# A change to a kernel

A Trainium2 kernel in raw Bass. Each change is traced through the code before it is run; then its result is given, and at the end why.

## The inputs

From the reference program:

~~~python
D_MODEL = 1024
BATCH = 1
SEQ = 512
DEPTH = 2
BRANCH_WIDTH = D_MODEL // 2
N_BRANCH = 3
POOL_WINDOWS = (2, 4, 8, 16)
POOL_GROUPS = len(POOL_WINDOWS)
POOL_WIDTH = BRANCH_WIDTH
POOL_GROUP_DIM = POOL_WIDTH // POOL_GROUPS
DA_HEAD_DIM = 64
DA_WIDTH = BRANCH_WIDTH
DA_HEADS = DA_WIDTH // (2 * DA_HEAD_DIM)
Q_BLOCK = 128
REL_BUCKETS = 32
REL_MAX_DIST = 128
RW_WIDTH = BRANCH_WIDTH
RW_HEAD_DIM = 64
RW_HEADS = RW_WIDTH // RW_HEAD_DIM
DECAY_RANK = 64
ICLR_RANK = 64
GATE_RANK = 128
RW_LOW = 2 * DECAY_RANK + 2 * ICLR_RANK + GATE_RANK
RW_SHIFT_WIDTH = 3 * RW_WIDTH + RW_LOW
RW_SPLITS = [RW_WIDTH, 2 * RW_WIDTH, 3 * RW_WIDTH,
             3 * RW_WIDTH + 2 * DECAY_RANK, 3 * RW_WIDTH + 2 * DECAY_RANK + 2 * ICLR_RANK]
GN_EPS = 64e-5
IN_SPLITS = [POOL_WIDTH, POOL_WIDTH + DA_WIDTH, POOL_WIDTH + 2 * DA_WIDTH,
             POOL_WIDTH + 3 * DA_WIDTH, POOL_WIDTH + 3 * DA_WIDTH + RW_SHIFT_WIDTH]
D_FF = 4 * D_MODEL
LN_EPS = 1e-5
CHUNK = 64
def setup_inputs(seed=0):
    out = dict(first_inputs(seed))
    for name, value in second_inputs(seed + 1).items():
        if name != "x":
            out[name + "_2"] = value
    return out
def setup_inputs(seed=0):
    import zlib
    import numpy as np
    out = dict(_drawn_inputs(seed))
    spreads = {}
    factors = {'ln0_b': 3.257,
     'pool_scale': 7.962,
     'da_lambda': 3.238,
     'da_subln_g': 8.0,
     'rw_w2': 8.0,
     'rw_a0': 8.0,
     'rw_a2': 2.734,
     'rw_k_k': 8.0,
     'rw_k_a': 8.0,
     'rw_r_k': 2.992,
     'rw_gn_g': 8.0,
     'rw_gn_b': 8.0,
     'b_gate': 8.0,
     'ln1_b': 3.347,
     'ln2_b': 3.345,
     'g_mix_2': 8.0,
     'b_in_2': 6.667,
     'qn_a_2': 8.0,
     'kn_a_2': 8.0,
     'qn_b_2': 8.0,
     'kn_b_2': 8.0,
     'rel_bias_2': 8.0,
     'g_ffn_2': 6.36}
    for name, (base, spread) in spreads.items():
        noise = np.random.default_rng([zlib.crc32(name.encode()), seed]).standard_normal(out[name].shape)
        drawn = base * np.exp(spread * noise) if base else spread * noise
        out[name] = jnp.asarray(drawn.astype(out[name].dtype))
    for name, factor in factors.items():
        out[name] = (out[name] * factor).astype(out[name].dtype)
    return out
~~~

## The kernel

This version passes the check below. Parts that the changes do not touch are left out, as marked.

~~~python
from contextlib import ExitStack
import math
import numpy as np
import concourse.bass as bass
from concourse import mybir
F32 = mybir.dt.float32
I32 = mybir.dt.int32
F32R = mybir.dt.float32r
ALU = mybir.AluOpType
ACT = mybir.ActivationFunctionType
AX = mybir.AxisListType
P = 128
S = 512
D = 1024
L = 2
TT = S // P
DT = D // P
RING = 2
UNIT = 4096
MODS = 6 * DT
MOD_SLOTS = 4
EARLY_GATES = 6
ALPHA = (2.0 * L) ** 0.25
LN_EPS = 1e-5
KAPPA = math.exp(-0.5)
GN_EPS = 64e-5
ROOT_GUESS = float(0x5f3759df)
POOL_WINDOWS = (2, 4, 8, 16)
PAD = 8
DH = 4
CH = 64
NC = S // CH
PAIRS = 4
GROUPS = 2 * PAIRS
AHEAD = 3
NSMALL = 1160
LEVELS = (2, 4, 8, 16, 32)
OFFSET = 12
AHEAD_BEATS = 7
UP_PIECE = 75
GU_PIECE = 56
HEAD = 4
ZT = 15
Z_ORDER = (4, 5, 6, 7, 12, 13, 14, 0, 1, 2, 3, 8, 9, 10, 11)
# ... lines 45 to 47 left out
TOPK = 128
TOP_STEPS = TOPK // 8 + 2
TOP_EARLY = 4
HQ = 8
NEG = -1.0e30
TAKEN = -3.0e38
EPS2 = 1e-6
INDEX_SCALE = (64 ** -0.5) * (8 ** -0.5)
UNITS1 = 35
UNITS2 = 31
X_LO = 27504
W_HI = X_LO + 4096
ARENA = W_HI + 4096 + 1000
UNITS = L * (UNITS1 + UNITS2)
def columns(spec):
    at, out = 0, {}
    for name, n in spec:
        out[name] = (at, at + n)
        at += n
    return out, at
CONST, NCONST = columns([
# ... lines 69 to 79 left out
def constants():
    c = np.zeros((P, NCONST), np.float32)
    def put(name, a):
        c[:a.shape[0], CONST[name][0]:CONST[name][0] + a.shape[1]] = a
# ... lines 84 to 95 left out
    put("level0", np.vstack([np.hstack([low(m) | one for m in LEVELS])] * 2))
    put("level1", np.vstack([np.hstack([low(m).T | one for m in LEVELS])] * 2))
    put("keep", np.ones((P, 1)) * (np.arange(S) % CH != 0))
    edges = []
    for side in (np.arange(PAD), np.arange(S - PAD, S)):
        for w in POOL_WINDOWS:
            hi, lo = np.minimum(side + w - w // 2, S), np.maximum(side - w // 2, 0)
            edges.append(1.0 / (hi - lo))
    put("edge", np.ones((P, 1)) * np.concatenate(edges)[None])
    theta = np.float32(500000.0) ** (-np.arange(0, 16, 2, dtype=np.float32) / np.float32(16))
    put("freq", np.ones((P, 1)) * theta[None].astype(np.float32))
    return c
def rel_buckets():
    rel = np.arange(-(S - 1), S)
    n = np.abs(rel)
    starts = [8, 12, 16, 23, 32, 46, 64, 91]
    large = 7 + sum((n >= s).astype(int) for s in starts)
    return np.where(rel > 0, 16, 0) + np.where(n < 8, n, np.minimum(large, 15))
def beats_of(g):
    j, d = g // 2, g % 2
    b0, b1 = ((0, 1), (2, 3))[d]
    turned = [("v_rows", j, (6,))] if d == 0 else []
    out = [[("prep", g, (b0, b1))], [], [("prep_w", g, ())], [], [("prep_a", g, ())], [], [("prep_b", g, ()), ("prep_ar", g, ())],
           [("gram", g, 0, (b0, b1))], [("gram", g, 1, (b0, b1)), ("unit", g, ())], [("turned", g, 0, (6,))] + turned,
           [("x0", g, (b0,)), ("turned", g, 1, (b1,))], [("turned", g, 2, (6,))]]
    for n in range(len(LEVELS)):
        last = n == len(LEVELS) - 1
        banks_a, banks_x, banks_t = (b0,), (b0,) if n else (6,), (b0,) if n == 0 or last else (6,)
        out += [[("inv_a", g, n, banks_a)] + ([("r0", g, (6,))] if last else []),
                ([] if last else [("inv_x", g, n, banks_x)]) + [("inv_t", g, n, banks_t)]]
    out += [[("wu", g, (b0, b1))], [("mq", g, (b0, b1))], [("oo", g, ())]]
    out += [[("link", g, i, (4 + i % 2,) if i < NC - 1 else ())] for i in range(NC)]
    if g == GROUPS - 1:
        out[-2].append(("ring_back", ()))
    if d:
        out[-1].append(("y_out", j, (7,)))
    return out
def steps_first(layer):
    out = []
    def add(name, *args, banks=()):
        out.append((name, args, banks))
    flip = 0
    add("pack_load")
    if layer == 0:
# ... lines 140 to 160 left out
    def project_one(name, i):
        nonlocal flip
        add(name, i, banks=((1, 5, 2, 6)[i] if i < HEAD else flip % 2,))
        flip += 1
    def project(name, n):
        for i in range(n):
            project_one(name, i)
# ... lines 168 to 268 left out
        last = tt == TT - 1
# ... lines 270 to 299 left out
        def of(*what):
            names = {"split": lambda n: ("split", (n,)), "qa": lambda n: ("qa_tile", (n,)), "out": lambda n: ("rows_out", ("qa", n))}
            return [names.get(name, lambda n: (name, (0, n)))(n) for name, n in what]
# ... lines 303 to 318 left out
def totals(steps, uses):
    times, banks = {}, [0] * 8
    for name, args in steps:
        times[name] = times.get(name, 0) + 1
    for which in uses.values():
        for b in which[0]:
            if b != "power":
                banks[b] += 1
    return times, banks, sum("power" in which[0] for which in uses.values())
def out_steps(add):
    add("out_open", 0, banks=(0, 1, 2, 3))
    for i in range(4):
        add("out", 0, i)
    add("out_open", 1, banks=(4, 5, 6, 7))
def down_steps(add, tiles):
    add("down_open", banks=tuple(range(8)))
    for m in range(tiles):
        if m == tiles // 2:
            add("next", 1)
        if m + AHEAD < tiles:
            add("hid_split", m + AHEAD)
        if m < (tiles - 1) // 4 * 4:
            add("down", m)
def tile_pieces(name, unit, n, args=()):
    return [((name, *args, i), unit + i // 4, DT, (0, DT), (i % 4 * P, i % 4 * P + P), ((name, *args, i), 0)) for i in range(n)]
def row_pieces(name, unit, args=(), width=512):
    return [((name, *args, i), unit, DT, (2 * i, 2 * i + 2), (0, width), None if i < 3 else ((name + "_open", *args), TT - 1))
            for i in range(4)]
def branch_pieces(n, unit):
    return [(("branch", n, 2 * j), unit, 4, (0, 4), (256 * j, 256 * j + 256), (("branch", n, 2 * j + 1), 0)) for j in range(4)]
def down_pieces(unit, tiles):
    last = (tiles - 1) // 4 * 4
    return [(("down", m) if m < last else ("down_last", 0), unit + m // 4, 4, (m % 4, m % 4 + 1), (0, D), None)
            for m in range(tiles)]
def first_pieces():
    out = tile_pieces("z", 0, ZT) + tile_pieces("u", 4, 4) + tile_pieces("q", 5, 4) + tile_pieces("k", 6, 4) + row_pieces("v", 7)
    for n in range(3):
        out += tile_pieces("gate", 8 + 3 * n, DT, (n,)) + branch_pieces(n, 10 + 3 * n)
    out += row_pieces("out", 17, (0,)) + tile_row_pieces(18)
    assert len(out) == UP_PIECE
    return out + tile_pieces("up", 19, FT1) + down_pieces(27, FT1)
def tile_row_pieces(unit):
    return [(("out_tile", 0), unit, DT, (2 * i, 2 * i + 2), (0, 512), (("out_open", 1), TT - 1)) for i in range(4)]
def with_splits(steps, pieces, floors, heads, placed=0):
    at = {(name,) + args: n for n, (name, args, _) in enumerate(steps)}
    first = [at[piece[0]] for piece in pieces]
    before, floor = {}, 0
    if ("split", placed - 1) not in at:
        steps = [("split", (p,), ()) for p in range(placed)] + steps
        at = {(name,) + args: n for n, (name, args, _) in enumerate(steps)}
# ... lines 369 to 374 left out
def number(steps):
    used, out, uses_of = {}, [], {}
    for name, args, banks in steps:
        uses = []
        for b in banks:
            uses.append(used.get(b, 0))
            used[b] = used.get(b, 0) + 1
        out.append((name, args))
        uses_of[(name,) + args] = (banks, uses)
    return out, uses_of
def steps_second():
    out = []
    def add(name, *args, banks=()):
        out.append((name, args, banks))
    def rows_of(name):
        add("rows_open", name, banks=(4, 5, 6, 7))
        for i in range(4):
            add("rows", name, i)
        for tt in range(TT):
            add("rows_out", name, tt)
# ... lines 395 to 404 left out
    def turns_of(name, n, banks=(2, 3)):
        for c in range(n):
            add("rows_T", name, c, banks=(banks[c % len(banks)],))
    rest = [(name, i, tt) for name in ("qb", "kb", "vb") for i in range(4) for tt in range(TT)]
    def more(n):
        for name, i, tt in rest[:n]:
            if (i, tt) == (0, 0):
                add("rows_open", name, banks=(4, 5, 6, 7))
            add(*(("rows", name, i) if tt == 0 else ("rows_more", name, i, tt)))
            if i == 3:
                add("rows_out", name, tt)
            if (i, tt) == (3, TT - 1):
                add("bias", name)
        del rest[:n]
# ... lines 419 to 527 left out
        last = tt == TT - 1
# ... lines 529 to 556 left out
def build(nc, stream, x_in, consts, pack1, ln_rows, edge1, pack2, edge2, pos, c_in, ada, out):
    ctx = ExitStack()
    def sbuf(name, cols, dt=F32, rows=P):
        return ctx.enter_context(nc.sbuf_tensor(name, [rows, cols], dt))
    def placed(name, cols):
        at = -(-nc.sbuf_base // 32) * 32
        return sbuf(name, cols), at
    def float32r_over(name, at, start, cols):
        return nc.alloc_sbuf_tensor_at(name, [P, cols], F32R, offset=at + 4 * start)
# ... lines 566 to 574 left out
    banks_all = ctx.enter_context(nc.psum_tensor("banks", [P, 8 * 512], F32))
    bank = [banks_all[:, 512 * b:512 * b + 512] for b in range(8)]
    def across(b):
        return banks_all[:, 512 * b + 256:512 * b + 768]
    def C(name, rows=P, first=0):
        a, b = CONST[name]
        return const[first:first + rows, a:b]
    def rows_tiles(t):
        return t[:, :].rearrange("p (k s) -> p k s", k=DT)
# ... lines 584 to 586 left out
    def tiny(n):
        small_at[0] += n
        assert small_at[0] <= NSMALL
        return small[:, small_at[0] - n:small_at[0]]
    def sem(name):
        return ctx.enter_context(nc.semaphore(name))
# ... lines 593 to 600 left out
    bank_full = [sem(f"bank{b}_full") for b in range(8)]
    bank_free = [sem(f"bank{b}_free") for b in range(8)]
# ... lines 603 to 609 left out
    def unit_of(ring_, n, k):
        s_ = n % RING
        return ring_[:, s_ * UNIT:(s_ + 1) * UNIT].rearrange("p (k c) -> p k c", k=k)
# ... lines 613 to 621 left out
    merged_lo = sem("merged_lo")
    def pair_product(out_, left, right, start, stop):
        first = nc.tensor.matmul(out_, left[1], right[0], start=start, stop=False)
        low = nc.tensor.matmul(out_, left[0], right[1], start=False, stop=False)
        return first, low, nc.tensor.matmul(out_, left[0], right[0], start=False, stop=stop)
# ... lines 627 to 631 left out
        def __init__(self, eng, before):
            self.eng, self.before = eng, before
        def wait_ge(self, s_, value):
            value += self.before.get(s_.name, 0)
            if value > 0:
                self.eng.wait_ge(s_, value)
        def drain(self):
            return self.eng.drain()
        def dma_start(self, *args, **kw):
            return self.eng.dma_start(*args, **kw)
    class Feed:
        def __init__(self, base, pieces, hid_, tiles, pairs, heads):
            self.base, self.pieces, self.hid, self.tiles, self.pairs = base, pieces, hid_, tiles, pairs
            self.heads = {first + i: (memory, i) for first, memory in heads.items() for i in range(HEAD)}
            self.at = {}
            for p, piece in enumerate(pieces):
                self.at.setdefault(piece[0], p)
            self.down = len(pieces) - tiles
            self.counted = {}
            for p, piece in enumerate(pieces):
                if piece[5] is None:
                    self.counted[p] = len(self.counted) + 1
        def unit(self, p):
            return self.pieces[p][1]
        def raw(self, p, memory=ring):
            _, unit, k, (r0, r1), (c0, c1), _ = self.pieces[p]
            return unit_of(memory, self.base + unit, k)[:, r0:r1, c0:c1]
        def wait_loaded(self, eng, unit):
            eng.wait_ge(slot_loaded[(self.base + unit) % RING], 16 * ((self.base + unit) // RING + 1))
        def hi(self, p):
            _, _, _, (r0, r1), (c0, c1), _ = self.pieces[p]
            memory, at_ = self.heads.get(p, (hi_ring, p % 4))
            a = memory[:, at_ * 1024:at_ * 1024 + (r1 - r0) * (c1 - c0)]
            return a.rearrange("p (k c) -> p k c", k=r1 - r0)
        def held_before(self, p):
            if p in self.heads:
                return None
            p -= 4
            p -= 4 if p in self.heads else 0
            return p if p >= 0 else None
        def weights(self, p):
            return self.hi(p), self.raw(p, ring_r)
        def hid_pair(self, m):
            a = self.pairs[:, (m % 4) * 1024:(m % 4 + 1) * 1024]
            return a[:, 0:512], a[:, 512:1024]
        def wait_used(self, eng, uses, p):
            if self.pieces[p][5] is None:
                eng.wait_ge(piece_used, self.counted[p])
            else:
                step, i = self.pieces[p][5]
                eng.wait_ge(bank_full[uses[step][0][i]], uses[step][1][i] + 1)
    def feed_scalar(act, feed, name, n, uses, hid_done):
        if name == "split":
            if n == 0 or feed.unit(n) != feed.unit(n - 1):
                feed.wait_loaded(act, feed.unit(n))
            if n >= 4 and feed.held_before(n) is not None:
                feed.wait_used(act, uses, feed.held_before(n))
            nc.scalar.activation(feed.hi(n), feed.raw(n), ACT.Copy).then_inc(split_hi, 1)
        else:
            if n >= 4:
                feed.wait_used(act, uses, feed.down + n - 4)
            hid_done(n)
            nc.scalar.activation(feed.hid_pair(n)[0], feed.hid[:, n, :], ACT.Copy).then_inc(hid_hi, 1)
    def feed_gpsimd(pool, feed, n):
        pool.wait_ge(split_hi, n + 1)
        nc.gpsimd.tensor_tensor(feed.raw(n, ring_r), feed.raw(n), feed.hi(n).bitcast(F32), ALU.subtract).then_inc(split_lo, 1)
    def feed_vector(dve, feed, n):
        dve.wait_ge(hid_hi, n + 1)
        hi, lo = feed.hid_pair(n)
        nc.vector.tensor_tensor(lo, feed.hid[:, n, :], hi.bitcast(F32), ALU.subtract).then_inc(hid_lo, 1)
    def feed_product(pe, feed, p, out_, begin, right, col=0, part=None, tokens=slice(0, S)):
        if not part:
            pe.wait_ge(split_lo, p + 1)
        release = begin(feed.unit(p))
        w = feed.weights(p)
        k = w[0].shape[1]
        for t in range(k) if part is None else range(2 * part, 2 * part + 2):
            first, _, last = pair_product(out_, [a[:, t, col:col + P] for a in w], [a[:, t, tokens] for a in right],
                                       t == 0, t == k - 1)
            if release and t == 0:
                first.then_inc(weights_used, 1)
        return last
    def feed_rows(pe, feed, p, i, banks, left, begin):
# ... lines 715 to 717 left out
        for tt in range(TT):
# ... lines 719 to 725 left out
            if i == 3:
                last.then_inc(bank_full[banks[tt]], 1)
        if i < 3:
            last.then_inc(piece_used, 1)
    def feed_row_tile(pe, feed, p, tt, left, begin, turned=()):
        for i in range(4):
            if i % 2 == 0:
# ... lines 733 to 738 left out
            for t in range(2):
                first, _, last = pair_product(bank[4 + tt][:, :], [a[:, 2 * i + t, tt * P:(tt + 1) * P] for a in left],
                                              [a[:, t, :] for a in w], i == 0 and t == 0, i == 3 and t == 1)
                if release and t == 0:
                    first.then_inc(weights_used, 1)
        last.then_inc(bank_full[4 + tt], 1)
    def feed_row_part(pe, feed, p, i, tt, b, left, begin):
        if tt == 0:
# ... lines 747 to 754 left out
        if i == 3:
            last.then_inc(bank_full[b], 1)
        elif tt == TT - 1:
            last.then_inc(piece_used, 1)
    def feed_down(pe, feed, name, n, uses, begin):
        last_unit = (feed.tiles - 1) // 4 * 4
        if name == "down_open":
            return
        if name == "down":
# ... lines 764 to 767 left out
            for half in range(2):
                for tt in range(TT):
# ... lines 770 to 773 left out
                    if release:
                        first.then_inc(weights_used, 1)
                        release = False
            last.then_inc(piece_used, 1)
            return
        for half in ((1,) if name == "down_rest" else (0,) if n == TT - 1 else (0, 1)):
            for m in range(last_unit, feed.tiles):
# ... lines 781 to 787 left out
                if release:
                    first.then_inc(weights_used, 1)
            last.then_inc(bank_full[n + 4 * half], 1)
        if n == TT - 1 and half == 1:
            low.then_inc(weights_used, 1)
    def chain(eng, step):
        n = 0
        def link(ins):
            nonlocal n
            ins.then_inc(step, 1)
            n += 1
            eng.wait_ge(step, n)
        return link
    def drained(eng, uses, *step, only=None):
        for i, (b, n) in enumerate(zip(*uses[step])):
            if b != "power" and only in (None, i):
                eng.wait_ge(bank_free[b], n + 1)
    def meet(eng, k):
        if k:
            eng.drain().then_inc(engines_done, 1)
            eng.wait_ge(engines_done, 4 * k)
    def region(start, tiles, cols=S):
        return arena[:, start:start + tiles * cols].rearrange("p (t c) -> p t c", t=tiles)
    pack = arena[:, 0:NPACK1]
    def K(name, i=0, n=None):
        a, b = PACK1[name]
        return pack[:, a + i:(b if n is None else a + i + n)]
# ... lines 815 to 817 left out
    def chunks(a, n):
        return a.rearrange("p (c a t) -> p c a t", c=NC, a=n)
    ARI = [arena[:, free + 1536 * n:free + 1536 * n + 1536].rearrange("p (a t) -> p a t", a=3) for n in range(3)]
    V = [arena[:, a_:a_ + 512].rearrange("p (q e k) -> p q e k", q=4, e=2) for a_ in (16744, 17256)]
    BB = [arena[:, a_:a_ + 1024].rearrange("p (a t) -> p a t", a=2) for a_ in (17768, 18792)]
    X, XT, T1 = [[arena[:, a_ + 512 * d:a_ + 512 * d + 512].rearrange("p (b t) -> p b t", b=8) for d in range(2)]
                 for a_ in (19816, 20840, 21864)]
    GM = [ring[:, 3072 * d:3072 * d + 3072].rearrange("p (q e b a t) -> p q e b a t", q=4, e=2, b=2, a=3) for d in range(2)]
    WU = [ring[:, 6144 + 1024 * d:7168 + 1024 * d].rearrange("p (q e a t) -> p q e a t", q=4, e=2, a=2) for d in range(2)]
    AR0 = [arena[:, a_:a_ + 1024].rearrange("p (q e a t) -> p q e a t", q=4, e=2, a=2) for a_ in (22888, W_HI)]
    QM = [chunks(arena[:, a_:a_ + 1024], 2) for a_ in (W_HI + 1024, W_HI + 2048)]
# ... lines 829 to 889 left out
    exp_done = sem("exp_done")
    prob_ready = sem("prob_ready")
    o_scaled = sem("o_scaled")
    merged_ready = sem("merged_ready")
    x_ready = sem("x_ready")
    roots_ready = sem("roots_ready")
    hid_ready = sem("hid_ready")
    lam_exp = sem("lam_exp")
    lam_sum = sem("lam_sum")
    HALVES = [(a, b) for a in range(2) for b in range(2)]
    def halves(g):
        return 17 * (g // 2) + 9 * (g % 2)
    def side(i):
        return slice(64 * i, 64 * i + 64)
    def wide(name, level):
        return name == "inv_t" and level in (0, len(LEVELS) - 1) or name in ("inv_a", "inv_x") and level > 0
    def first_tensor(pe, k_, layer, uses):
        feed = feed1[layer]
        seen = {}
        def mm(out_, lhsT, rhs, start, stop):
            return nc.tensor.matmul(out_, lhsT, rhs, start=start, stop=stop)
        def take(b, n):
            pe.wait_ge(bank_free[b], n)
        def begin(n):
            if n in seen:
                return False
            seen[n] = True
            feed.wait_loaded(pe, n)
            return n > 0 and n not in (3, 4)
        def step(name, *args):
            banks, use = uses[(name,) + tuple(args)]
            if name == "opened":
                meet(pe, k_)
            if name == "z_half":
# ... lines 924 to 927 left out
                elif args[0] == 0:
                    for turned in (0, 4):
                        pe.wait_ge(bank_free[turned], 2 - TT)
                feed_product(pe, feed, feed.at["z", args[0]], bank[b][:, 0:S // 2], begin, x_pair, tokens=slice(0, S // 2))
            elif name in ("z", "u", "q", "k"):
# ... lines 933 to 964 left out
                    ins = nc.tensor.transpose(bank[b][0:8, tt * P:(tt + 1) * P], power[:, tt * 8:tt * 8 + 8], C("ident"))
                ins.then_inc(bank_full[b], 1)
            elif name == "kk_scale":
                j, b = args[0], banks[0]
                take(b, use[0])
                drained(pe, uses, "kk_turn")
                mm(bank[b][:, :], C("expand", 8)[:, j * P:(j + 1) * P], temp[0:8, 4, :], True, True).then_inc(bank_full[b], 1)
            elif name == "v_rows":
                j, b = args[0], banks[0]
# ... lines 974 to 976 left out
                    ins = nc.tensor.transpose(bank[b][:, q * P:(q + 1) * P], z[:, 8 + j, q * P:(q + 1) * P], C("ident"))
                ins.then_inc(bank_full[b], 1)
            elif name == "prep":
# ... lines 980 to 983 left out
                for which, b, n in ((0, banks[0], use[0]), (1, banks[1], use[1])):
                    take(b, n)
                    h = slice(64 * d, 64 * d + 64)
                    w = K(("w2", "a2")[which])[h, j * P:(j + 1) * P]
                    mm(bank[b][:, :], w, z[h, 12 + which, :], True, True).then_inc(bank_full[b], 1)
            elif name == "gram":
                g, n = args
                A, B = ARI[g % 3], BB[g % 2]
                if n == 0:
                    pe.wait_ge(prep_ab, g + 1)
                for b, m in zip(banks, use):
                    take(b, m)
                for i in range(2):
                    for part in range(2):
                        for p_, e in HALVES:
                            c = 4 * n + 2 * i + p_
                            ins = mm(bank[banks[e]][side(p_), (2 * i + part) * P:(2 * i + part + 1) * P],
                                     B[side(e), part, c * CH:(c + 1) * CH], A[side(e), 0:2, c * CH:(c + 1) * CH],
                                     True, True)
                            if (i, part, p_) == (1, 1, 1):
                                ins.then_inc(bank_full[banks[e]], 1)
            elif name == "turned":
                g, which = args
                b = banks[0]
                take(b, use[0])
                for q in range(4):
                    src = ARI[g % 3][:, 0, q * P:(q + 1) * P] if which == 0 else BB[g % 2][:, which - 1, q * P:(q + 1) * P]
                    ins = nc.tensor.transpose(bank[b][:, q * P:(q + 1) * P], src, C("ident"))
                ins.then_inc(bank_full[b], 1)
            elif name in ("x0", "r0", "inv_a", "inv_x", "inv_t"):
                g, d = args[0], args[0] % 2
                for b, m in zip(banks, use):
                    take(b, m)
                if name == "x0":
                    pe.wait_ge(first_done, g + 1)
                elif name == "r0":
                    drained(pe, uses, "gram", g, 1)
                    drained(pe, uses, "v_rows", g // 2)
                elif name != "inv_a":
                    drained(pe, uses, "inv_a", g, args[1])
                    if args[1]:
                        drained(pe, uses, "inv_t", g, args[1] - 1)
                elif args[1]:
                    drained(pe, uses, "inv_x", g, args[1] - 1)
                else:
                    drained(pe, uses, "x0", g)
                level = args[1] if len(args) > 1 else 0
                for q in range(4):
                    for e in range(2):
                        for p_ in range(2):
                            n, straight, crossed = 2 * q + e, side(p_), side(p_ ^ e)
                            h = crossed if level and name in ("inv_x", "inv_t") else straight
                            to = crossed if name == "inv_a" and level or name == "inv_t" and level < len(LEVELS) - 1 else straight
                            left, right = {"x0": (XT[d][h, n, :], C("ident2")[h]), "r0": (GM[d][h, q, e, 1, 0, :], V[g // 2 % 2][h, q, e, :]),
                                           "inv_a": (GM[d][h, q, e, 0, 0, :], X[d][h, n, :]), "inv_x": (XT[d][h, n, :], T1[d][h, n, :]),
                                           "inv_t": (T1[d][h, n, :], XT[d][h, n, :])}[name]
                            at = (4 * e + q if wide(name, level) else n) * CH
                            to = across(banks[0])[to, at:at + CH] if wide(name, level) else bank[banks[0]][to, at:at + CH]
                            ins = mm(to, left, right, True, True)
                ins.then_inc(bank_full[banks[0]], 1)
            elif name == "wu":
                g, d = args[0], args[0] % 2
                for b, m in zip(banks, use):
                    take(b, m)
                drained(pe, uses, "turned", g, 0)
                drained(pe, uses, "r0", g)
                drained(pe, uses, "inv_t", g, len(LEVELS) - 1)
                for q in range(4):
                    for e in range(2):
                        for p_ in range(2):
                            h = side(p_)
                            ins = mm(bank[banks[q // 2]][h, (q % 2 * 2 + e) * P:(q % 2 * 2 + e + 1) * P], XT[d][h, 2 * q + e, :],
                                     AR0[d][h, q, e, :, :].rearrange("p a t -> p (a t)"), True, True)
                    if q % 2:
                        ins.then_inc(bank_full[banks[q // 2]], 1)
            elif name == "mq":
                g, d = args[0], args[0] % 2
                for b, m in zip(banks, use):
                    take(b, m)
                drained(pe, uses, "wu", g)
                drained(pe, uses, "turned", g, 1)
                for q in range(4):
                    for e, p_ in HALVES:
                        ins = mm(bank[banks[p_]][side(e), q * P:(q + 1) * P], WU[d][side(p_), q, e, 0, :],
                                 GM[d][side(p_), q, e, 0, 1:3, :].rearrange("p a t -> p (a t)"), True, True)
                        if (q, e) == (3, 1):
                            ins.then_inc(bank_full[banks[p_]], 1)
            elif name == "oo":
                g, d, j = args[0], args[0] % 2, args[0] // 2
                (y_bank,), (y_use,) = uses[("y_out", j)]
                if d == 0:
                    take(y_bank, y_use)
                drained(pe, uses, "turned", g, 2)
                drained(pe, uses, "wu", g)
                for p_ in range(2):
                    h = side(p_)
                    pe.wait_ge(halves_done, halves(g) + p_)
                    for q in range(4):
                        c = 2 * q + p_
# ... lines 1083 to 1121 left out
            elif name == "gn_mean":
                j, b = args[0], banks[0]
                take(b, use[0])
                drained(pe, uses, "y_out", j)
                mm(bank[b][:, :], C("ones_head"), yc[:, j, :], True, True).then_inc(bank_full[b], 1)
            elif name == "gn_out":
                j = args[0]
# ... lines 1129 to 1133 left out
                pe.wait_ge(yc_bonus, j + 1)
                mm(bank[banks[1]][:, :], C("ones_head"), temp[:, 5, :], True, True).then_inc(bank_full[banks[1]], 1)
                take(banks[2], use[2])
                pe.wait_ge(low_ready, 1)
                mm(bank[banks[2]][:, :], K("g2", j * P, P), z[:, 14, :], True, True).then_inc(bank_full[banks[2]], 1)
            elif name == "pool_mix":
                g, b = args[0], banks[0]
                take(b, use[0])
                pe.wait_ge(mixed_ready, g + 1)
                mm(bank[b][:, :], K("pool_w", g * P, P), u_pad[:, g, PAD:PAD + S], True, True).then_inc(bank_full[b], 1)
            elif name == "att_qk":
                n = args[0]
# ... lines 1146 to 1160 left out
                    ins = nc.tensor.transpose(bank[banks[0]][:, kt * P:(kt + 1) * P], prob[n % 4][:, 0, kt * P:(kt + 1) * P], C("ident"))
# ... lines 1162 to 1178 left out
                    ins = nc.tensor.transpose(bank[b][:, qt * P:(qt + 1) * P], o_tok[:, qt, h * P:(h + 1) * P], C("ident"))
# ... lines 1180 to 1211 left out
                        ins = nc.tensor.transpose(bank[b][:, k * P:(k + 1) * P], x_tok[:, tt, (4 * i + k) * P:(4 * i + k + 1) * P], C("ident"))
# ... lines 1213 to 1230 left out
    def last_read(act):
        act.wait_ge(bank_full[2 * TT - 1], 0)
    def normed(layer, which, tt):
        return ((which + 1) % 3 if layer == 0 else which) * TT + tt + 1
    def turn_scalar(act, tt, banks, use):
        for i in range(2):
            act.wait_ge(bank_full[banks[i]], use[i] + 1)
            nc.scalar.activation(x_pair[0][:, 4 * i:4 * i + 4, tt * P:(tt + 1) * P],
                                 bank[banks[i]][:, :].rearrange("p (k s) -> p k s", k=4), ACT.Copy).then_inc(turned_hi, 1)
    def turn_vector(dve, tt, banks, turned):
        here = slice(tt * P, (tt + 1) * P)
        for i in range(2):
            dve.wait_ge(turned_hi, turned + i + 1)
            nc.vector.tensor_tensor(x_pair[1][:, 4 * i:4 * i + 4, here], bank[banks[i]][:, :].rearrange("p (k s) -> p k s", k=4),
                                    x_pair[0][:, 4 * i:4 * i + 4, here].bitcast(F32), ALU.subtract).then_inc(bank_free[banks[i]], 1)
    def first_scalar(act, k_, layer, uses, link):
        feed = feed1[layer]
        def filled(b, n):
            act.wait_ge(bank_full[b], n + 1)
        def f(out_, in_, func, **kw):
            return nc.scalar.activation(out_, in_, func, **kw)
        def step(name, *args):
# ... lines 1253 to 1305 left out
                    f(temp[:, i, :], bank[banks[i]][:, :], ACT.Tanh, scale=0.5,
                      bias=half_w0[:, col:col + 1]).then_inc(bank_free[banks[i]], 1)
            elif name == "prep_a":
                g = args[0]
                d = g % 2
                act.wait_ge(prep_sum, g + 1)
                total = temp[:, 2, :].rearrange("p (c t) -> p c t", c=NC)[:, :, CH - 1 if d == 0 else 0]
                f(decay_end[g % 4], total, ACT.Exp, scale=-KAPPA)
                f(temp[:, 4, :], temp[:, 2, :], ACT.Exp, scale=-KAPPA)
                link(f(temp[:, 3, :], temp[:, 3, :], ACT.Exp, scale=-KAPPA))
                f(temp[:, 2, :], temp[:, 2, :], ACT.Exp, scale=KAPPA).then_inc(prep_exp, 1)
            elif name == "turned":
                g, which = args
                d = g % 2
                filled(b, n)
                out_ = AR0[d][:, :, :, 0, :] if which == 0 else GM[d][:, :, :, which - 1, 2, :]
                f(out_, bank[b][:, :].rearrange("p (q e k) -> p q e k", q=4, e=2), ACT.Copy).then_inc(bank_free[b], 1)
            elif name in ("inv_x", "inv_t") and wide(name, args[1]):
                filled(b, n)
                f((XT if name == "inv_t" else X)[args[0] % 2].rearrange("p (q e) t -> p e q t", e=2),
                  across(b).rearrange("p (e q t) -> p e q t", e=2, q=4), ACT.Copy).then_inc(bank_free[b], 1)
            elif name in ("x0", "inv_x", "inv_t"):
                filled(b, n)
                f((XT if name == "inv_t" else X)[args[0] % 2], bank[b][:, :].rearrange("p (b t) -> p b t", b=8), ACT.Copy)\
                    .then_inc(bank_free[b], 1)
            elif name == "r0":
                filled(b, n)
                f(AR0[args[0] % 2][:, :, :, 1, :], bank[b][:, :].rearrange("p (q e k) -> p q e k", q=4, e=2), ACT.Copy)\
                    .then_inc(bank_free[b], 1)
            elif name == "wu":
                for i in range(2):
                    filled(banks[i], use[i])
                    f(WU[args[0] % 2][:, 2 * i:2 * i + 2, :, :, :].rearrange("p q e a t -> p (q e a t)"), bank[banks[i]][:, :], ACT.Copy)\
                        .then_inc(bank_free[banks[i]], 1)
            elif name == "link" and banks:
                g, i = args
                d, c = g % 2, (i, NC - 1 - i)[g % 2]
                filled(b, n)
                f(state[:, d, (i + 1) % 2, :], bank[b][:, 0:CH], ACT.Copy, scale=decay_end[g % 4][:, c:c + 1]).then_inc(bank_free[b], 1)
            elif name == "y_out":
                filled(b, n)
                f(yc[:, args[0], :], bank[b][:, :], ACT.Copy).then_inc(bank_free[b], 1)
            elif name == "gn":
                for j in range(PAIRS):
                    drained(act, uses, "gn_mean", j)
                    f(temp[:, j, :], yc[:, j, :], ACT.Square).then_inc(yc_squared, 1)
            elif name == "u":
                i = args[0]
# ... lines 1354 to 1438 left out
    def load_late(act):
        b = CONST["ident"][1]
        act.dma_start(pack, pack1[0:P, :]).then_inc(pack_loaded, 16)
        act.dma_start(const[:, b:], consts[:, b:]).then_inc(const_loaded, 16)
    def load_chunk(act, layer, j):
        at_ = (layer * MODS + j) * P
        act.dma_start(mod_slot[j % MOD_SLOTS], ada[at_:at_ + P, :]).then_inc(mod_loaded[j % MOD_SLOTS], 16)
# ... lines 1446 to 1470 left out
    def first_vector(dve, k_, layer, uses, link):
        feed = feed1[layer]
        V = nc.vector
        def filled(b, n):
            dve.wait_ge(bank_full[b], n + 1)
        def again(b, n):
            dve.wait_ge(bank_free[b], n + 1)
        def cols(ap, n, k):
            return ap.rearrange("p (c t) -> p c t", c=n)
        def step(name, *args):
# ... lines 1481 to 1534 left out
                    link(V.tensor_copy(cols(ARI[n][:, 2, :], NC, CH), C("ident2").unsqueeze(1).to_broadcast([P, NC, CH])))
# ... lines 1536 to 1577 left out
            elif name == "prep_ar":
# ... lines 1579 to 1582 left out
                A = ARI[g % 3]
# ... lines 1584 to 1594 left out
            elif name == "unit":
# ... lines 1596 to 1600 left out
                link(V.tensor_tensor(low_t, low_t, C("ident2").unsqueeze(1).to_broadcast([P, 8, CH]), ALU.add))
                V.tensor_tensor(XT[d], low_t, up.unsqueeze(1).to_broadcast([P, 8, CH]), ALU.mult).then_inc(first_done, 1)
            elif name == "inv_a":
                g, lev = args
# ... lines 1605 to 1612 left out
            elif name == "mq":
                g, d = args[0], args[0] % 2
                for p_ in range(2):
                    dve.wait_ge(bank_full[banks[p_]], use[p_] + 1)
                    V.tensor_tensor(QM[d].rearrange("p (q two) a t -> p q two a t", two=2)[:, :, p_, :, :],
                                    bank[banks[p_]][:, :].rearrange("p (q a t) -> p q a t", q=4, a=2),
                                    ARI[g % 3][:, 1:3, :].rearrange("p a (q two t) -> p q two a t", q=4, two=2)[:, :, p_, :, :], ALU.add).then_inc(bank_free[banks[p_]], 1)
            elif name == "gn_mean":
                j = args[0]
# ... lines 1622 to 1659 left out
            elif name == "pool_mix":
# ... lines 1661 to 1665 left out
                A, B, U = pool_tmp[:, 0, :], pool_tmp[:, 1, :], u_pad[:, g, :]
# ... lines 1667 to 1673 left out
                F = (A, B, A, B)[g]
# ... lines 1675 to 1788 left out
    def K2(name, i=0, n=None):
        a, b = PACK2[name]
        return pack_b[:, a + i:(b if n is None else a + i + n)]
# ... lines 1792 to 1818 left out
    def gate2_at(k, dt):
        return gates2_early[dt] if k == 0 and dt < EARLY_GATES else gates2[:, dt, :]
    def rel2_at(h):
        return rel2[:, (h + HQ // 2) % HQ, :]
# ... lines 1823 to 1867 left out
    LATE = ("qb", "kb", "vb")
    staged_order = ["qa", "qi", "misc", "qb", "kb"]
    HEADS_LATE = ("qb", "kb")
    def stage_use(uses, name):
        return [("rows_open", name)]
    ROWS = {"qa": (0, 512), "qi": (512, 512), "misc": (2560, 200), "qb": (1024, 512), "kb": (1536, 512), "vb": (2048, 512)}
    TWO_PI = (6.28125, 0.0019350051879882812, 2 * math.pi - 6.28125 - 0.0019350051879882812)
    ROUND = 12582912.0
    def setup_scalar(act):
        act.wait_ge(angles_ready, 1)
        nc.scalar.activation(rope_cs, angle, ACT.Sin)
    def setup_vector(dve, link):
        V = nc.vector
# ... lines 1881 to 1893 left out
    def second_tensor(pe, k_, layer, uses):
        feed = feed2[layer]
        seen = {}
        def mm(out_, lhsT, rhs, start, stop):
            return nc.tensor.matmul(out_, lhsT, rhs, start=start, stop=stop)
        def take(b, n):
            pe.wait_ge(bank_free[b], n)
        def begin(n):
            if n in seen:
                return False
            seen[n] = True
            feed.wait_loaded(pe, n)
            return n > 0
        def step(name, *args):
# ... lines 1908 to 1915 left out
                    ins = nc.tensor.transpose(bank[b][:, c * P:(c + 1) * P], gt_wide[:, c, :], C("ident"))
# ... lines 1917 to 1924 left out
                        ins = nc.tensor.transpose(bank[banks[i]][:, k * P:(k + 1) * P], src, C("ident"))
# ... lines 1926 to 1948 left out
                    ins = nc.tensor.transpose(bank[b][:, tt * P:(tt + 1) * P], src, C("ident"))
# ... lines 1950 to 1959 left out
            elif name == "s_qk":
# ... lines 1961 to 1968 left out
                queries = (q2T, k2T)[a][hh, h // 2, qt * P:(qt + 1) * P]
                mm(bank[b][:, 0:(qt + 1) * P], queries, keys, True, True).then_inc(bank_full[b], 1)
            elif name == "s_tr":
                a, i = args
# ... lines 1973 to 1976 left out
                    ins = nc.tensor.transpose(bank[b][:, kt * P:(kt + 1) * P], prob2[a][:, i % 4, kt * P:(kt + 1) * P], C("ident"))
# ... lines 1978 to 1997 left out
                    ins = nc.tensor.transpose(bank[b][:, c * P:(c + 1) * P], y_rows[:, qt % 2, c * P:(c + 1) * P], C("ident"))
# ... lines 1999 to 2043 left out
    def second_scalar(act, k_, layer, uses, link):
        feed = feed2[layer]
        def f(out_, in_, func, **kw):
            return nc.scalar.activation(out_, in_, func, **kw)
        def step(name, *args):
# ... lines 2049 to 2052 left out
            def filled(b_=None, n_=None):
                act.wait_ge(bank_full[b if b_ is None else b_], (n if b_ is None else n_) + 1)
# ... lines 2055 to 2145 left out
            elif name == "s_turn":
# ... lines 2147 to 2150 left out
                if a == 0:
                    f(y2_value[:, :, here], turned, ACT.Copy).then_inc(bank_free[b], 1)
                else:
                    f(y2_hi[1][:, :, here], turned, ACT.Copy).then_inc(branch_hi, 1)
                if a == 0 and qt == TT - 1:
                    act.dma_start(arena[:, 13104:15152], edge2[layer * P:(layer + 1) * P, HQ // 2 * S:HQ * S]).then_inc(rel_loaded_2, 16)
# ... lines 2157 to 2213 left out
    def second_vector(dve, k_, layer, uses, link):
        feed = feed2[layer]
        V = nc.vector
        def power_of(proj):
            return power_kb if proj == "kb" else power
        def again(b_, n_):
            dve.wait_ge(bank_free[b_], n_ + 1)
# ... lines 2221 to 2225 left out
            def filled(b_=None, n_=None):
                dve.wait_ge(bank_full[b if b_ is None else b_], (n if b_ is None else n_) + 1)
# ... lines 2228 to 2483 left out
    phases, before = [], {}
    for k in range(2 * L):
        first, layer = k < L, k % L
        steps, uses = steps_first(layer) if first else steps_second()
# ... lines 2488 to 2490 left out
    def perform(eng, first_program, second_program, *extra):
        programs = [(first_program if first else second_program)(Side(eng, begun), k, layer, uses, *extra)
                    for k, (first, layer, _, _, uses, begun) in enumerate(phases)]
        for k, phase in enumerate(phases):
            for name, args in phase[3]:
                if name != "next":
                    programs[k](name, *args)
                elif k + 1 < len(phases):
                    for early, its_args in phases[k + 1][2][args[0]]:
                        programs[k + 1](early, *its_args)
    block = ctx.enter_context(nc.Block())
    @block.sync
    def _(sp):
        for tt in range(TT):
            sp.dma_start(x_tok[:, tt, :], x_in[tt * P:(tt + 1) * P, :]).then_inc(x_loaded[tt], 16)
        with sp.Fori(0, UNITS // RING) as r:
            for s_ in range(RING):
                sp.wait_ge(weights_used, r * RING + (s_ + 1))
                sp.dma_start(ring[:, s_ * UNIT:(s_ + 1) * UNIT],
                             stream[bass.ds(r * (RING * P) + s_ * P, P), :]).then_inc(slot_loaded[s_], 16)
    @block.tensor
    def _(pe):
        pe.sem_inc(weights_used, RING)
        perform(pe, first_tensor, second_tensor)
    @block.scalar
    def _(act):
        a, b = CONST["ident"]
        act.dma_start(const[:, a:b], consts[:, a:b]).then_inc(ident_loaded, 16)
        act.dma_start(rows, ln_rows[2 * L * P:(2 * L + 1) * P, :]).then_inc(rows_loaded, 16)
        act.dma_start(pos_i[:, :], pos).then_inc(aux_loaded, 16)
        perform(act, first_scalar, second_scalar, chain(act, act_step))
        act.wait_ge(out_stored, 16 * TT)
    @block.gpsimd
    def _(pool):
        nc.gpsimd.memset(half_minus, -0.5).then_inc(setup_done, 1)
        pool.wait_ge(setup_done, 1)
        perform(pool, first_gpsimd, second_gpsimd)
    @block.vector
    def _(dve):
        perform(dve, first_vector, second_vector, chain(dve, dve_step))
    ctx.close()
def unit_rows(w, width):
    k = w.shape[0] // P
    u = np.zeros((P, UNIT // width, width), np.float32)
    u[:, :k, :w.shape[1]] = w.reshape(k, P, w.shape[1]).transpose(1, 0, 2)
    return u.reshape(P, UNIT)
def columns_of(v):
    return v.reshape(-1, P).T
# ... lines 2539 to 2553 left out
def first_pack(i, l):
    lam_init = 0.8 - 0.6 * math.exp(-0.3 * l)
    rep = lambda a: np.broadcast_to(a.reshape(1, -1), (P, a.size))
    parts = [i["rw_w2"][l].reshape(P, 512), i["rw_a2"][l].reshape(P, 512), i["rw_g2"][l], rep(i["da_lambda"][l]), np.full((P, 1), lam_init, np.float32),
             np.full((P, 1), 1.0 - lam_init, np.float32)]
    for name in ("pool_scale", "b_gate", "rw_mu_prev", "rw_mu_next", "rw_w0", "rw_a0", "rw_k_k", "rw_k_a", "rw_r_k",
                 "rw_gn_g", "rw_gn_b", "da_subln_g"):
        parts.append(columns_of(i[name][l].reshape(-1)))
    parts.append(i["pool_w"][l].transpose(1, 0, 2).reshape(P, 512))
    return np.concatenate(parts, axis=1).astype(np.float32, copy=False)
# ... lines 2564 to 2581 left out
def second_pack(i, l):
    rep = lambda a: np.broadcast_to(a.reshape(1, -1), (P, a.size))
    b, ada = i["b_in_2"][l], i["b_ada_2"][l]
    parts = [rep(b[0:512]), rep(b[640:1152]), rep(b[1224:2760]), rep(np.concatenate([b[512:640], b[1152:1224]]))]
    parts += [rep(i[n][l]) for n in ("qn_a_2", "kn_a_2")]
    parts += [columns_of(np.tile(i[n][l], 2)) for n in ("qn_b_2", "kn_b_2")]
    parts += [columns_of(ada), columns_of(i["g_mix_2"][l]), columns_of(i["g_ffn_2"][l]), columns_of(b[2760:])]
    return np.concatenate(parts, axis=1)
def second_biases(i, l):
    apart = np.arange(P)[:, None] - np.arange(S)[None, :] + S - P
    return i["rel_bias_2"][l][:, np.clip(apart, -63, 256) + 63].transpose(1, 0, 2).reshape(P, HQ * S)
def kernel(**inputs):
# ... lines 2594 to 2623 left out
    for name, a in arrays.items():
        a = arrays[name] = np.ascontiguousarray(a)
        t[name] = nc.dram_tensor(name, a.shape, mybir.dt.from_np(a.dtype), kind="ExternalInput").ap()
    t["out"] = nc.dram_tensor("out", (S, D), F32, kind="ExternalOutput").ap()
# ... lines 2628 to 2632 left out
~~~

## The check

Each version is built for the chip and then run in the instruction-level simulator with its race detector on. The run must end, and the outputs must be finite and agree with the reference within bounds. A version can fail by a data race, a semaphore race, a deadlock, NaN or inf, wrong values, a read of memory that it has not written, or a refusal by the build. The simulator fills memory that was never written with NaN and refuses most reads of bytes that still belong to an earlier tile.

## Change 1, to the kernel above

~~~diff
--- before.py
+++ after.py
@@ -116,12 +116,12 @@
     b0, b1 = ((0, 1), (2, 3))[d]
     turned = [("v_rows", j, (6,))] if d == 0 else []
     out = [[("prep", g, (b0, b1))], [], [("prep_w", g, ())], [], [("prep_a", g, ())], [], [("prep_b", g, ()), ("prep_ar", g, ())],
-           [("gram", g, 0, (b0, b1))], [("gram", g, 1, (b0, b1)), ("unit", g, ())], [("turned", g, 0, (6,))] + turned,
-           [("x0", g, (b0,)), ("turned", g, 1, (b1,))], [("turned", g, 2, (6,))]]
+           [("gram", g, 0, (b0, b1))], [("gram", g, 1, (b0, b1)), ("unit", g, ())], [("turned", g, 0, (b0,))] + turned,
+           [("x0", g, (b0,)), ("turned", g, 1, (b1,))], [("turned", g, 2, (6,)), ("r0", g, (b0,))]]
     for n in range(len(LEVELS)):
         last = n == len(LEVELS) - 1
-        banks_a, banks_x, banks_t = (b0,), (b0,) if n else (6,), (b0,) if n == 0 or last else (6,)
-        out += [[("inv_a", g, n, banks_a)] + ([("r0", g, (6,))] if last else []),
+        banks_a, banks_x, banks_t = (b0,), (b0,) if n else (6,), (6,) if n else (b0,)
+        out += [[("inv_a", g, n, banks_a)],
                 ([] if last else [("inv_x", g, n, banks_x)]) + [("inv_t", g, n, banks_t)]]
     out += [[("wu", g, (b0, b1))], [("mq", g, (b0, b1))], [("oo", g, ())]]
     out += [[("link", g, i, (4 + i % 2,) if i < NC - 1 else ())] for i in range(NC)]
@@ -902,7 +902,7 @@
     def side(i):
         return slice(64 * i, 64 * i + 64)
     def wide(name, level):
-        return name == "inv_t" and level in (0, len(LEVELS) - 1) or name in ("inv_a", "inv_x") and level > 0
+        return name == "inv_t" and level == 0 or name in ("inv_a", "inv_x") and level > 0 or name == "r0"
     def first_tensor(pe, k_, layer, uses):
         feed = feed1[layer]
         seen = {}
@@ -1006,9 +1006,18 @@
                 g, which = args
                 b = banks[0]
                 take(b, use[0])
-                for q in range(4):
-                    src = ARI[g % 3][:, 0, q * P:(q + 1) * P] if which == 0 else BB[g % 2][:, which - 1, q * P:(q + 1) * P]
-                    ins = nc.tensor.transpose(bank[b][:, q * P:(q + 1) * P], src, C("ident"))
+                if which == 0:
+                    drained(pe, uses, "gram", g, 1)
+                    for q in range(4):
+                        for e in range(2):
+                            for p_ in range(2):
+                                at = (4 * e + q) * CH
+                                ins = mm(across(b)[side(p_ ^ e), at:at + CH], ARI[g % 3][side(e), 0, (2 * q + p_) * CH:(2 * q + p_ + 1) * CH],
+                                         C("ident2")[side(e)], True, True)
+                else:
+                    drained(pe, uses, "turned", g, 0)
+                    for q in range(4):
+                        ins = nc.tensor.transpose(bank[b][:, q * P:(q + 1) * P], BB[g % 2][:, which - 1, q * P:(q + 1) * P], C("ident"))
                 ins.then_inc(bank_full[b], 1)
             elif name in ("x0", "r0", "inv_a", "inv_x", "inv_t"):
                 g, d = args[0], args[0] % 2
@@ -1019,6 +1028,7 @@
                 elif name == "r0":
                     drained(pe, uses, "gram", g, 1)
                     drained(pe, uses, "v_rows", g // 2)
+                    drained(pe, uses, "turned", g, 1)
                 elif name != "inv_a":
                     drained(pe, uses, "inv_a", g, args[1])
                     if args[1]:
@@ -1033,7 +1043,7 @@
                         for p_ in range(2):
                             n, straight, crossed = 2 * q + e, side(p_), side(p_ ^ e)
                             h = crossed if level and name in ("inv_x", "inv_t") else straight
-                            to = crossed if name == "inv_a" and level or name == "inv_t" and level < len(LEVELS) - 1 else straight
+                            to = crossed if name == "inv_a" and level or name in ("inv_t", "r0") else straight
                             left, right = {"x0": (XT[d][h, n, :], C("ident2")[h]), "r0": (GM[d][h, q, e, 1, 0, :], V[g // 2 % 2][h, q, e, :]),
                                            "inv_a": (GM[d][h, q, e, 0, 0, :], X[d][h, n, :]), "inv_x": (XT[d][h, n, :], T1[d][h, n, :]),
                                            "inv_t": (T1[d][h, n, :], XT[d][h, n, :])}[name]
@@ -1051,11 +1061,11 @@
                 for q in range(4):
                     for e in range(2):
                         for p_ in range(2):
-                            h = side(p_)
-                            ins = mm(bank[banks[q // 2]][h, (q % 2 * 2 + e) * P:(q % 2 * 2 + e + 1) * P], XT[d][h, 2 * q + e, :],
+                            h = side(p_ ^ e)
+                            ins = mm(bank[banks[e]][side(p_), q * P:(q + 1) * P], XT[d][h, 2 * q + e, :],
                                      AR0[d][h, q, e, :, :].rearrange("p a t -> p (a t)"), True, True)
-                    if q % 2:
-                        ins.then_inc(bank_full[banks[q // 2]], 1)
+                        if q == 3:
+                            ins.then_inc(bank_full[banks[e]], 1)
             elif name == "mq":
                 g, d = args[0], args[0] % 2
                 for b, m in zip(banks, use):
@@ -1318,8 +1328,12 @@
                 g, which = args
                 d = g % 2
                 filled(b, n)
-                out_ = AR0[d][:, :, :, 0, :] if which == 0 else GM[d][:, :, :, which - 1, 2, :]
-                f(out_, bank[b][:, :].rearrange("p (q e k) -> p q e k", q=4, e=2), ACT.Copy).then_inc(bank_free[b], 1)
+                if which == 0:
+                    f(AR0[d][:, :, :, 0, :].rearrange("p q e k -> p e q k"), across(b).rearrange("p (e q k) -> p e q k", e=2, q=4), ACT.Copy)\
+                        .then_inc(bank_free[b], 1)
+                else:
+                    f(GM[d][:, :, :, which - 1, 2, :], bank[b][:, :].rearrange("p (q e k) -> p q e k", q=4, e=2), ACT.Copy)\
+                        .then_inc(bank_free[b], 1)
             elif name in ("inv_x", "inv_t") and wide(name, args[1]):
                 filled(b, n)
                 f((XT if name == "inv_t" else X)[args[0] % 2].rearrange("p (q e) t -> p e q t", e=2),
@@ -1330,12 +1344,12 @@
                     .then_inc(bank_free[b], 1)
             elif name == "r0":
                 filled(b, n)
-                f(AR0[args[0] % 2][:, :, :, 1, :], bank[b][:, :].rearrange("p (q e k) -> p q e k", q=4, e=2), ACT.Copy)\
+                f(AR0[args[0] % 2][:, :, :, 1, :].rearrange("p q e k -> p e q k"), across(b).rearrange("p (e q k) -> p e q k", e=2, q=4), ACT.Copy)\
                     .then_inc(bank_free[b], 1)
             elif name == "wu":
                 for i in range(2):
                     filled(banks[i], use[i])
-                    f(WU[args[0] % 2][:, 2 * i:2 * i + 2, :, :, :].rearrange("p q e a t -> p (q e a t)"), bank[banks[i]][:, :], ACT.Copy)\
+                    f(WU[args[0] % 2][:, :, i, :, :].rearrange("p q a t -> p q (a t)"), bank[banks[i]][:, :].rearrange("p (q c) -> p q c", q=4), ACT.Copy)\
                         .then_inc(bank_free[banks[i]], 1)
             elif name == "link" and banks:
                 g, i = args
~~~

### Trace

**Step 1. The hunks.**
- `beats_of`: `turned g 0` moves from bank 6 to b0. `r0` moves from the last level (bank 6) to the `turned g 2` beat on b0. `inv_t` uses b0 at level 0 and bank 6 at every later level.
- `wide`: last-level `inv_t` leaves, `r0` joins. `across(b)` is 256 columns of bank b, then 256 of b+1.
- PE `turned`: which==0 becomes sixteen 64x64 matmuls into `across(b)` after a gram drain. The others also drain `turned g 0`.
- PE `r0`: drains `turned g 1`. `to` is crossed for `r0` and for every `inv_t`.
- PE `wu`: operands come from `side(p_ ^ e)`, the bank is chosen by e, and the increment is at q==3.
- ScalarE: new layouts evacuate `turned 0` and `r0` to AR0, and `wu` to WU.

**Step 2. Order on b0 and b1.** Take g=0, b0=0, b1=1. The beats are gram0 at 7, gram1 at 8, turned0 at 9, x0 and turned1 at 10, turned2 and r0 at 11, levels at 12 to 21, wu at 22, mq at 23.
turned0 writes bank 0 columns 256-511 and bank 1 columns 0-255, yet `take` covers bank 0 only. Could gram1's data in bank 1 still be read? `drained(pe, uses, "gram", g, 1)` loops over both banks, so both are free.
x0 takes bank 0, which waits for ScalarE's `bank_free` of turned0. turned1's own take on bank 1 sees only gram's release, but `drained(pe, uses, "turned", g, 0)` waits for the read that spans both banks. This closes.

**Step 3. `r0` across banks 0 and 1.** Its take waits for x0's evacuation, and `drained(pe, uses, "turned", g, 1)` waits for bank 1. `inv_a` level 0 then takes bank 0 after r0's ScalarE read. Nothing of this group uses bank 1 as its own until wu.
The last wide user before wu is now `inv_a` level 4. wu's take of bank 0 waits for its release, and that protects the half in bank 1 as well. For odd g the same holds with banks 2 and 3.

**Step 4. Another group in between?** With OFFSET 12, if groups start that far apart, g+2 begins at beat 24 of g, after mq at 23. Group g+1 uses the other pair. The filler steps and the interleaving are partly left out, so their banks cannot be checked. The printed beats give no overlap.

**Step 5. Bank 6.** The final `inv_t` at beat 21 may stand beside a neighbour's `v_rows` at beat 9. `number` gives each use its count from the common step list, and take and filled use those counts. Removing turned0 and r0 from bank 6 renumbers both sides together. No fixed count of bank 6 is printed.

**Step 6. Row tiles within a bank.** The Trainium skill's PSUM page warns that unordered TensorE writes from different row tiles of one tiling mode into one bank and quadrant collide.
- turned0: rows are `side(e)`, columns `side(p_ ^ e)`. e=0 goes to bank 0 from rows 0-63 only. e=1 (at = 256 + 64q) goes to bank 1 from rows 64-127 only.
- r0: straight rows to crossed columns. In the e=0 bank row p_ goes to column p_. In the e=1 bank row p_ goes to column 1-p_. Each quadrant sees one row tile.
- Last `inv_t`: crossed rows to crossed columns, so rows 0-63 always feed partitions 0-63. Sharing bank 6 without `wide` is sound.
- wu: rows `side(p_^e)` to `side(p_)`, one bank per e. Each quadrant again has one row tile.

**Step 7. turned0's values.** lhsT is `ARI[side(e), 0, chunk]`, K=64 channels by 64 tokens. rhs is `C("ident2")[side(e)]`, 64x64, as the x0 operand and the `[P, NC, CH]` broadcast show. The output is token by channel. For q=1, e=1, p_=0 it takes chunk 2, lands on partitions 64-127 at offset 320, and ScalarE's "(e q k)" view puts it at AR0[64:128, 1, 1, 0, :]. AR0 thus holds e=1 with its sides swapped. The operands start on the same partition.
Is ident2 loaded for PE, which now reads it before x0? VectorE's `tensor_copy` from ident2 into ARI's slot 2 needs it. VectorE's gram release, if evacuation is there, follows; the evacuating lines and earlier const waits are left out. Earlier PE `kk_scale` also reads the late-loaded constants if "expand" lies after "ident", but that layout is left out. No missing load is shown.

**Step 8. Does r0 match that layout?** Its inputs stay straight: GM[h,q,e,1,0] and V[h,q,e], ordered by the gram and v_rows drains. v_rows at beat 9, or in the previous group for odd g, precedes r0 at 11, so this wait cannot point forward. The output is crossed at (4e+q)*64, and ScalarE reads across by e,q,k into slot 1. It equals turned0's layout.

**Step 9. XT through the levels.** Level 0 `inv_t`: straight in, crossed out. Level 2: h crossed, out crossed, bank 6 at n*64, evacuated by the plain `(b t)` view since `wide` is false. Level 4: the same, so XT ends crossed. Above level 0 `inv_x` still reads crossed XT and T1 and gives straight X. The last level has no `inv_x` that would expect another form.
wu reads XT and AR0 both at `side(p_ ^ e)`, which hold chunk 2q+p_, and writes `side(p_)`. Straight WU results, as mq expects.

**Step 10. wu's counts and evacuation.** `if q == 3` stands after the p_ loop inside e: bank 0 is signalled after (3,0,1), bank 1 after (3,1,1), once each. By the Trainium skill's TensorE page matmuls complete in program order, so each signal covers its bank. Columns are q*128 to q*128+127, ending at 512. ScalarE writes bank i to `WU[:, :, i, :, :]`; (a t) is contiguous, 128 wide, with q as "(q c)". This closes on shape and place.

**Step 11. Older readers of AR0.** r0 now writes at beat 11 rather than near 20. The printed reader of AR0[d] is wu of g-2, at beat 22 of that group, two beats before g starts under OFFSET 12. PE order then carries it: the bank_full of r0 follows that wu. mq and oo take WU after `drained(... "wu", g)`; part of oo is left out. ARI[g%3] is not rewritten before g+3.

**Step 12. Deadlock.** Each new drain (gram1 before turned0, turned0 before turned1 and turned2, turned1 before r0) names an earlier step in the shared list. ScalarE evacuates turned0, x0, turned1, turned2, r0 in PE's order. No cycle forms.

**Step 13. Weighing.** The riskiest access is the cross-bank write of turned0 and r0 into b1. It is closed by the gram drain, `drained(pe, uses, "turned", g, 0)` and `drained(pe, uses, "turned", g, 1)`. The crossed layout agrees among turned0, r0, `inv_t` and wu. What remains is hidden fillers and the hidden constant wait. The forecast is a pass.

Verdict before the run: it passes the check (chance of passing: 88 in 100).

### Result

The version passed the check. It also gave the right result on a Trainium2 chip.

## Why change 1 passed

A near version failed with a data race:

~~~text
PsumBankConflict: PSUM bank conflict (core 0): PE WRITE(banks) and the earlier Activation READ(banks) both use PSUM bank 1, partitions 64-95, and nothing orders them: the earlier instruction is Activation instruction #75 and engine PE is only synchronized with Activation instructions through #74.
Prior Instruction I-26185 : ACT Activation wait:S[bank1_full]>=9 out=[dt.float32@ring_set+128:[[8192, 128], [384, 8], [1, 64]]] in=[dt.float32@banks_set+512:[[4096, 128], [1, 512]], 0, 1, 0] func=ActivationFunctionType.Copy  update:S[bank1_free]++1
[cut]
~~~

From that version to this one:

~~~diff
--- before.py
+++ after.py
@@ -1029,4 +1029,5 @@
                     drained(pe, uses, "gram", g, 1)
                     drained(pe, uses, "v_rows", g // 2)
+                    drained(pe, uses, "turned", g, 1)
                 elif name != "inv_a":
                     drained(pe, uses, "inv_a", g, args[1])
~~~

`r0` names only b0, but `wide` now makes it write `across(b0)`, so its e=1 half lands in the next bank. `take` covers b0 alone. The last use of b1 before that is `turned g 1`, which ScalarE evacuates to GM. `drained(pe, uses, "turned", g, 1)` makes PE wait for that release.

The near version lacked only this line. Its message names an Activation read of `banks_set+512` (bank 1) into `ring_set+128` with step 384. That is `GM[d][:, :, :, which - 1, 2, :]` with d=0 and which=1, the evacuation of `turned g 1`. PE was synchronized only through #74, likely the x0 evacuation behind the take of bank 0. The PE write is likely r0's: its first e=1 product (q=0, p_=0) goes to `side(1)` at column 256 of `across(0)`, which is bank 1 from partition 64, and the message says 64-95.

The original kernel put `r0` narrow in bank 6, whose own take protected it.

The rule is stated by the message and by the Trainium skill's PSUM page: two engines on one bank and quadrant must be ordered, whatever columns they touch. On a chip the near version risks `PSUM_COLLISION` and damaged data (not run). This version gave the right result there.

The trace in hindsight. Step 3 decided it: it asked what covers r0's second bank and quoted the very drain that the near version lacked. Step 2 did the same for turned0. Steps 6, 8, 9 and 10 recount correctly, including the row tiles, the crossed layout and wu's one signal per bank. Steps 4 and 5 rested partly on the hidden interleaving, step 7 on hidden constant waits, and step 11 in part on hidden lines of oo and ARI's writers. The check settles these for the simulator, and the chip run gave the right result as well.

To carry over. When a product that names one PSUM bank is widened to spill into the next, find the last reader of the second bank and the wait that covers it, since the take of the first bank need not reach that far.
